# A change to a kernel

A Trainium2 kernel in raw Bass. Each change is traced through the code before it is run; then its result is given, and at the end why.

## The inputs

From the reference program:

~~~python
D_MODEL = 1024
BATCH = 1
SEQ = 512
DEPTH = 2
EPS = 1e-6
NEG_INF = -1e30
FORCED_SCORE = 1e9
NSA_HEADS = 8
NSA_KV_GROUPS = 2
NSA_HEAD_DIM = 64
CMP_BLOCK = 32
CMP_STRIDE = 16
CMP_HIDDEN = 256
SEL_BLOCK = 64
SEL_TOP_N = 16
WINDOW = 512
NSA_Q_BLOCK = 64
MLA_HEADS = 8
MLA_Q_RANK = 256
MLA_KV_RANK = 128
MLA_NOPE_DIM = 64
MLA_ROPE_DIM = 32
MLA_V_DIM = 64
ROPE_THETA = 10000.0
ATTN_Q_BLOCK = 128
REL_BUCKETS = 32
REL_MAX_DIST = 128
CONV_WIDTH = 3
D_FF = 2816
N_EXPERTS = 8
TOP_K = 2
D_FF_EXPERT = 1408
MOE_ROW_BLOCK = 256
NSA_Q_W = NSA_HEADS * NSA_HEAD_DIM
NSA_KV_W = NSA_KV_GROUPS * NSA_HEAD_DIM
NSA_GATE_W = NSA_HEADS * 3
EVEN_IN_SIZES = (NSA_Q_W,) + (NSA_KV_W,) * 6 + (NSA_GATE_W, MLA_Q_RANK, MLA_KV_RANK, MLA_ROPE_DIM)
EVEN_IN_W = sum(EVEN_IN_SIZES)
MIX_OUT_W = NSA_HEADS * NSA_HEAD_DIM + MLA_HEADS * MLA_V_DIM
CHUNK = 64
SSM_WIDTH = D_MODEL // 4
SSM_GROUP = 16
SSM_GROUPS = SSM_WIDTH // SSM_GROUP
SSM_STATE = 64
GMLP_WIDTH = D_MODEL // 4
def setup_inputs(seed=0):
    out = dict(first_inputs(seed))
    for name, value in second_inputs(seed + 1).items():
        if name != "x":
            out[name + "_2"] = value
    return out
def setup_inputs(seed=0):
    import zlib
    import numpy as np
    out = dict(_drawn_inputs(seed))
    spreads = {}
    factors = {'nsa_q_norm': 7.212,
     'nsa_k_norm': 3.805,
     'nsa_cmp_pos': 2.939,
     'mla_cq_norm': 3.705,
     'mla_ckv_norm': 3.895,
     'mla_q_norm': 4.744,
     'mla_k_norm': 5.407,
     'moe_b_router': 3.222,
     'attn_norm_g_2': 3.213,
     'ssm_a_re_2': 64.0,
     'ssm_a_im_2': 38.568,
     'ssm_log_dt_2': 40.048,
     'ssm_b_re_2': 53.88,
     'ssm_b_im_2': 53.64,
     'ssm_c_re_2': 54.096,
     'ssm_c_im_2': 54.704,
     'ssm_b_glu_2': 64.0,
     'gmlp_v_g_2': 8.0,
     'gmlp_b_s_2': 7.371,
     'q_norm_g_2': 8.0,
     'k_norm_g_2': 8.0,
     'lambda_k2_2': 3.829,
     'subln_g_2': 40.933,
     'ffn_norm_g_2': 4.272,
     'conv_b_2': 4.24}
    for name, (base, spread) in spreads.items():
        noise = np.random.default_rng([zlib.crc32(name.encode()), seed]).standard_normal(out[name].shape)
        drawn = base * np.exp(spread * noise) if base else spread * noise
        out[name] = jnp.asarray(drawn.astype(out[name].dtype))
    for name, factor in factors.items():
        out[name] = (out[name] * factor).astype(out[name].dtype)
    return out
~~~

## The kernel

This version passes the check below. Parts that the changes do not touch are left out, as marked.

~~~python
import math
from contextlib import ExitStack
import numpy as np
import concourse.bass as bass
from concourse import mybir
F32 = mybir.dt.float32
F32R = mybir.dt.float32r
I32 = mybir.dt.int32
U32 = mybir.dt.uint32
ALU = mybir.AluOpType
ACT = mybir.ActivationFunctionType
P = 128
T = 512
NT = T // P
D = 1024
KD = D // P
HN, DH = 8, 64
NC = 31
QK = 96
FF = 2816
KF = FF // P
NE, FE = 8, 1408
KE = FE // P
CAP = 160
TAIL = CAP - P
VECS = 544
PER_BANK = 512 // CAP
L2 = 2
# ... lines 29 to 31 left out
BUCKETS, MAX_DIST = 32, 128
REV = T + P
# ... lines 34 to 37 left out
UNITS = 3
ROUND = 12582912.0
TWO_PI_HI = 6.28125
# ... lines 41 to 53 stand in the diff
    def put(name, a):
        at, w = CONST[name]
        a = np.asarray(a, f)
        c[:a.shape[0], at:at + w] = a
    put("ident", np.eye(P))
    put("mean64", np.kron(np.eye(2), np.full((64, 64), 1 / 64)))
    put("mean256", np.full((P, P), 1 / 256))
    put("mean128", np.full((P, P), 1 / 128))
    put("mean96", np.full((QK, QK), f(1) / f(96)))
    rotm, rotd = np.zeros((QK, QK)), np.zeros((P, P))
    for m, start, half in ((rotm, 64, 16), (rotd, 0, 32), (rotd, 64, 32)):
# ... lines 65 to 94 left out
    put("linit", np.tile(li, (P, 1)))
    put("omli", np.tile(1 - li, (P, 1)))
# ... lines 97 to 102 left out
    t5 = np.zeros((BUCKETS + 1, REV), f)
    t5[bucket, np.arange(REV)] = 8.0
# ... lines 105 to 107 left out
def build(nc, A, out, upto=99):
    ctx = ExitStack()
    with ctx:
# ... lines 111 to 118 left out
        cst = sb("cst", CONSTS)
# ... lines 120 to 123 left out
        hid_r = turns.enter_context(nc.sbuf_tensor("hid_parts", [P, 2 * KE * T], F32R))
# ... lines 125 to 136 left out
        t5_dram = nc.dram_tensor("t5_skew", (P * HN * REV,), F32).ap()
        def region(base, *dims):
            n = int(np.prod(dims))
            ap = arena[:, base:base + n]
            if len(dims) == 2:
                return ap.rearrange("p (a b) -> p a b", a=dims[0])
            return ap
        def c(name):
            at, w = CONST[name]
            return cst[:, at:at + w]
# ... lines 147 to 153 left out
        band = region(4352, HN, T)
# ... lines 155 to 159 left out
        t5rows = region(8448, HN, REV)
        rowbuf = region(16640, 5, P)
        t5hot = region(17408, REV)
        relb = region(18048, 8)
        relw = region(18688, HN, P)
# ... lines 165 to 186 left out
        slotT = scat_r[:, 0:2 * D].rearrange("p (e b t) -> p e b t", e=2, b=2)
        y_hi = scat_r[:, 2 * D:4 * D].rearrange("p (b d) -> p b d", b=2)
        y_lo = scat_r[:, 4 * D:6 * D].rearrange("p (b d) -> p b d", b=2)
        hid_hi = hid_r[:, 0:KE * T].rearrange("p (k t) -> p k t", k=KE)
        hid_lo = hid_r[:, KE * T:2 * KE * T].rearrange("p (k t) -> p k t", k=KE)
        unit_buf = unit_r[:, :].rearrange("p (u a n) -> p u a n", u=UNITS, a=2)
        onehot = region(6 * D, NT, CAP)
        xg = region(6 * D + 640, KD, CAP)
        hidE = region(6 * D + 1920, KE, CAP)
        yT = region(6 * D + 3680, KD, CAP)
        sgE = region(6 * D + 4960, 2, CAP)
        xn4 = region(12544, NT, D)
        uT = region(0, 2, T)
        ugv = region(1024, NT, T)
        qD = region(3072, 4, T)
        kD = region(5120, 4, T)
        vD = region(7168, NT, T)
# ... lines 204 to 209 left out
        Bd = region(SCR, 2, D)
        Cd = region(SCR + 2048, 2, D)
# ... lines 212 to 227 left out
        ssq = small_cols(4)
        lnv = small_cols(4)
        rstd = small_cols(4)
# ... lines 231 to 263 left out
        def S(name):
            if name not in made:
                made[name] = ctx.enter_context(nc.semaphore(name))
            return made[name]
# ... lines 268 to 279 left out
        def filled_sem(key):
            return (over_filled if over(key) else bank_filled)[number[key] % BANKS], number[key] // BANKS + 1
        def bank(key):
            return psum[number[key] % BANKS]
        def wait_filled(eng, key):
            eng.wait_ge(*filled_sem(key))
            return bank(key)
        def drained_sem(key):
            return (over_drained if over(key) else bank_drained)[number[key] % BANKS]
        def wait_drained(eng, key):
            eng.wait_ge(drained_sem(key), number[key] // BANKS + 1)
# ... lines 291 to 385 left out
        for stage, us in (("a1", units1), ("a2_0", units2), ("a2_1", units2)):
            steps[stage] = (_n, [(u, t) for u in us for t in range(NT)])
            _n += len(us) * NT
        def bias_of(u, t):
            n = keys_of(u, t)
            if u["kind"] == "cmp":
                at = T - P + NC - P * t
                return band[:, u["h"], at:at + 16 * (n - 1) + 1:16]
            if u["kind"] in ("sel", "win"):
                return band[:, u["h"], T - n:T]
            return (c("bandm") if u["kind"] == "mla" else c("bandd"))[:, T - n:T]
        NORMS = ["ev_mix", "ev_ffn", "od_mix", "od_ffn", "at0", "ff0", "at1", "ff1"]
        norm_gain = {"ev_mix": ("ev_mix_norm", 0), "ev_ffn": ("ev_ffn_norm", 0), "od_mix": ("od_mix_norm", 0),
                     "od_ffn": ("od_ffn_norm", 0), "at0": ("attn_norm_g_2", 0), "at1": ("attn_norm_g_2", 8),
                     "ff0": ("ffn_norm_g_2", 0), "ff1": ("ffn_norm_g_2", 8)}
        norm_after = {"ev_ffn": "out1", "od_mix": "ffn1", "od_ffn": "out_od", "at0": f"moe{NE - 1}",
                      "ff0": "out2_0", "at1": "ffn2_0", "ff1": "out2_1"}
        SPLIT_NORMS = ["ev_ffn", "od_mix", "at0", "ff0", "at1", "ff1"]
        units = []
        unit_of = {}
        before_over = []
        last_down = {2: "out1", 3: "ffn1", 4: "out_od", 5: f"moe{NE - 1}", 6: "out2_0", 7: "ffn2_0",
# ... lines 408 to 413 stand in the diff
            def claim(key):
                n = tiles[over(key)]
                tiles[over(key)] += 1
                assert key not in number, key
                number[key] = n
                if n >= BANKS:
                    pe.wait_ge(drained_sem(key), n // BANKS)
                return psum[n % BANKS]
            def fill(ins, key):
                ins.then_inc(filled_sem(key)[0], 1)
            def chunk(*parts, over=False):
                queue, count = (over_chunks, landed_over) if over else (chunks, landed)
                slot = len(queue) % SLOTS
                count[slot] += 16 * len(parts)
                queue.append([slot, parts, None])
                pe.wait_ge((over_landed if over else slot_landed)[slot], count[slot])
                return ring[:, slot * SLOT:(slot + 1) * SLOT]
            splits = [0]
            def split_chunk(stage, *parts):
# ... lines 433 to 441 left out
                chunks.append([slot, parts, (S("units_split"), len(units))])
                return mine
            def unit(n):
                pe.wait_ge(S("units_split"), n + 1)
                return unit_buf[:, n % UNITS, 0, :], unit_buf[:, n % UNITS, 1, :]
            def matmul3(ps, a, b, start, stop):
                pe.matmul(ps, a[0], b[0], start=start, stop=False)
                pe.matmul(ps, a[0], b[1], start=False, stop=False)
                return pe.matmul(ps, a[1], b[0], start=False, stop=stop)
            def fmajor3(key, n):
                ps = claim(key)
                hi, lo = unit(n)
                for k in range(KD):
                    cut = slice(k * P, (k + 1) * P)
                    ins = matmul3(ps[:, :], (hi[:, cut], lo[:, cut]), (x_hi[:, k, :], x_lo[:, k, :]), k == 0,
                                  k == KD - 1)
                fill(ins, key)
# ... lines 459 to 487 stand in the diff
            def ffn3(stage, s, Wa, Wb, Wd):
                for half in range(2):
                    for j in range(KE * half, KE * (half + 1)):
# ... lines 491 to 498 stand in the diff
                ps = claim(key) if reuse is None else reuse
                for k in range(KD):
                    ins = pe.matmul(ps[rows_at:rows_at + m, 0:n], w[:, k * width + at:k * width + at + m],
                                    src[:, k, :], start=k == 0, stop=k == KD - 1)
                if reuse is None:
                    fill(ins, key)
# ... lines 505 to 507 left out
            def norm_stage(s):
                i = NORMS.index(s)
                for t in range(NT):
                    pe.wait_ge(S("xn_scaled"), NT * i + t + 1)
                    for half in range(2):
                        ps = claim(("nt", s, t, half))
# ... lines 514 to 552 left out
            def attention(stage):
                base, todo = steps[stage]
                for i in range(-3, len(todo)):
# ... lines 556 to 572 left out
                    if i >= 0:
# ... lines 574 to 583 left out
                        fill(ins, ("O", j))
            def turn_mix(s, src, tiles, first):
                for t in range(NT):
                    for half in range((tiles + 3) // 4):
                        ps = claim(("mt", s, t, half))
                        for k in range(min(4, tiles - 4 * half)):
                            kk = 4 * half + k
                            ins = pe.transpose(ps[:, k * P:(k + 1) * P], src[:, t, kk * P:(kk + 1) * P], c("ident"))
                        fill(ins, ("mt", s, t, half))
                wait_drained(pe, ("mt", s, NT - 1, (tiles + 3) // 4 - 1))
            def tmajor(s, kh, lhs, W, c0=0, halves=2):
                for n in range(halves):
                    ps = [claim(("dn", s, n, t)) for t in range(NT)]
                    for k0 in range(0, kh, 4):
# ... lines 598 to 610 stand in the diff
                            sem = S("over_rows_used" if o else "rows_used")
                            ins.then_inc(sem, 1)
                            (over_chunks if o else chunks)[-1][2] = (sem, used[o])
                        else:
                            release_by(("dn", s, n, NT - 1))
            used = [0, 0]
            def up_pairs(s, n_pairs, Wa, Wb, src=xnT, width=T, after_first=None):
                for j in range(n_pairs):
                    w = chunk((0, KD, P, Wa[:, j * P:(j + 1) * P]), (KD * P, KD, P, Wb[:, j * P:(j + 1) * P]),
                              over=s.startswith("over"))
                    fmajor(("up", s, j, 0), w, P, 0, P, src=src, n=width)
# ... lines 622 to 633 stand in the diff
                ps = claim(("vec", a))
                for r in range(a, b):
# ... lines 636 to 641 stand in the diff
                if name in ("q0", "q2"):
                    t0 = int(name[1])
                    parts = [(64 * (2 * (t - t0) + gr), KD, 64, W_in[:, 256 * gr + 64 * t:256 * gr + 64 * t + 64], 256)
                             for t in (t0, t0 + 1) for gr in range(2)]
                    mm1.w = chunk(*parts)
                    fmajor(key, mm1.w, 256, 0, P)
                elif name in ("q1", "q3"):
                    fmajor(key, mm1.w, 256, P, P, release=True)
                elif name == "ks":
# ... lines 651 to 658 left out
                elif name == "kw":
# ... lines 660 to 675 left out
                    chunks[ks_chunk][2] = filled_sem(key)
# ... lines 677 to 714 left out
                elif name[:2] == "mq":
                    h = int(name[2])
                    if h == 0:
# ... lines 718 to 726 left out
                        wait_drained(pe, ("g1", "cq", "raw", 1))
# ... lines 728 to 735 left out
                elif name[:2] == "mk":
                    h = int(name[2])
                    if h == 0:
                        wait_drained(pe, ("g1", "ckv", "raw", 0))
# ... lines 740 to 763 left out
            W = A["od_w_in"][0]
            for j in range(KD):
                us = pair_chunk("od", W[:, D + j * P:D + (j + 1) * P], W[:, 2 * D + j * P:2 * D + (j + 1) * P])
                fmajor3(("od", j, "c"), us[0])
                fmajor3(("od", j, "u"), us[1])
                if j % 2 == 1:
# ... lines 770 to 777 stand in the diff
            w = chunk((0, KD, 8, A["moe_w_router"][0]))
            ps = claim(("router",))
# ... lines 780 to 783 left out
            fill(ins, ("router",))
            release_by(("router",))
            ps = claim(("places",))
            pe.wait_ge(S("routed_ready"), 1)
            for t in range(NT):
                for a in range(t + 1):
                    pe.matmul(ps[:, t * 8:(t + 1) * 8], c("before" if a == t else "mean128"),
                              routed[:, a * 8:(a + 1) * 8], start=a == 0, stop=a == t)
            for t in range(NT):
                ins = pe.matmul(ps[:, 32:40], c("mean128"), routed[:, t * 8:(t + 1) * 8], start=t == 0,
# ... lines 794 to 835 left out
            for e in range(NE):
# ... lines 837 to 843 left out
                wait_drained(pe, ("up", f"moe{e}", KE - 1, 1))
# ... lines 845 to 862 left out
            with pe.If(n_tokens > CAP):
# ... lines 864 to 866 left out
                for e in range(NE):
                    up_pairs(f"over{e}", KE, A["moe_w_gate"][0, e], A["moe_w_up"][0, e])
                    wait_drained(pe, ("up", f"over{e}", KE - 1, 1))
                    tmajor(f"over{e}", KE, lambda k, e=e: hid[:, 11 * (e % 2) + k, :], A["moe_w_down"][0, e])
                for t in range(NT):
                    wait_drained(pe, ("dn", f"over{NE - 1}", 1, t))
            if upto <= 5:
                return
            for l in range(L2):
                norm_stage(f"at{l}")
                W = A["w_in_2"][l]
                us = pair_chunk(f"in{l}", W[:, 0:P], W[:, P:2 * P])
# ... lines 879 to 931 left out
                for t in range(NT):
# ... lines 933 to 937 left out
                    fill(ins, ("sgu", l, t))
                pe.wait_ge(S("rope_done"), 16 + 8 * (l + 1))
                wait_drained(pe, ("dn", f"vd{l}", 0, NT - 1))
# ... lines 941 to 948 left out
                if upto <= 7 + 2 * l:
                    return
# ... lines 951 to 957 stand in the diff
                    sp.wait_ge(*queue[n - SLOTS][2])
                for part in parts:
                    at, kn, w, src = part[:4]
                    pitch = part[4] if len(part) > 4 else w
                    base = slot * SLOT + (at if pitch != w else at)
                    if pitch == w:
                        dst = ring[:, base:base + kn * w].rearrange("p (k n) -> p k n", k=kn)
                    else:
                        dst = ring[:, slot * SLOT:slot * SLOT + kn * pitch].rearrange(
                            "p (k n) -> p k n", k=kn)[:, :, at:at + w]
                    sp.dma_start(dst, src.rearrange("(k p) n -> p k n", p=P)).then_inc(sems[slot], 16)
            for n in range(len(chunks) + 1):
                if n in before_over:
                    sp.wait_ge(S("most_ready"), 1)
                    n_tokens = sp.value_load(most_i[0:1, 0:1], min_val=0, max_val=T)
                    with sp.If(n_tokens > CAP):
                        for q in range(n - SLOTS, n):
                            sp.wait_ge(*chunks[q][2])
                        for q in range(len(over_chunks)):
                            load(over_chunks, q, over_landed)
                        for t in range(NT):
                            wait_drained(sp, ("dn", f"over{NE - 1}", 1, t))
                if n < len(chunks):
                    load(chunks, n, slot_landed)
            for t in range(NT):
                wait_drained(sp, ("dn", last_down, 1, t))
                sp.dma_start(out[0, t * P:(t + 1) * P, :], x[:, t, :]).then_inc(S("out_written"), 16)
            sp.wait_ge(S("out_written"), 16 * NT)
        @block.scalar
        def _(act):
            n_link = [0]
            def link(ins):
                n_link[0] += 1
                ins.then_inc(S("act_chain"), 1)
                act.wait_ge(S("act_chain"), n_link[0])
            def drain(ins, key):
# ... lines 994 to 1034 stand in the diff
                if len(dst.shape) == 3:
                    src = src.rearrange("p (k q) -> p k q", k=4)
                rounded[0] += 1
                act.activation(dst, src, ACT.Copy).then_inc(S("tile_rounded"), 1)
            def round_input(s, t):
                for half in range(2):
                    wait_drained(act, ("nt", s, t, half))
                    round_tile(x_hi[:, 4 * half:4 * half + 4, t * P:(t + 1) * P])
# ... lines 1043 to 1052 stand in the diff
                            act.activation(sq[0:g["rows"], sq_n[0] % 3, 0:g["w"]], ps[0:g["rows"], 0:g["w"]],
                                           ACT.Square).then_inc(S("squares_ready"), 1)
                            sq_n[0] += 1
                    if i >= 1:
# ... lines 1057 to 1062 left out
                        drain(act.activation(rt[0:r, n % 2, 0:w], ps[0:r, 0:w], ACT.Ln, bias=c("eps")[0:r]), key)
                        wait_drained(act, key)
                        act.activation(rt[0:r, n % 2, 0:w], rt[0:r, n % 2, 0:w], ACT.Exp, scale=-0.5)\
                           .then_inc(S("rms_ready"), 1)
                        rt_n[0] += 1
            def attention(stage):
                base, todo = steps[stage]
                for i in range(-2, len(todo)):
                    if i + 2 < len(todo):
# ... lines 1072 to 1077 left out
                        act.activation(p_buf[:, j % 3, 0:n], s_buf[:, j % 3, 0:n], ACT.Exp, scale=u["scale"],
                                       bias=nmx[:, j % 8:j % 8 + 1], accum_out=psumsum[:, j % 8:j % 8 + 1])\
                           .then_inc(S("probs_ready"), 1)
                    if 0 <= i + 1 < len(todo):
# ... lines 1082 to 1089 left out
                        drain(act.activation(pT_buf[0:w, j % 2, 0:kts * P], ps[0:w, 0:kts * P], ACT.Copy), ("T", j))
            def turn_mix(s, tiles, first):
                for t in range(NT):
                    for half in range((tiles + 3) // 4):
                        ps = wait_filled(act, ("mt", s, t, half))
                        n = min(4, tiles - 4 * half)
                        k0 = first + 4 * half
                        drain(act.activation(xnT[:, k0:k0 + n, t * P:(t + 1) * P],
# ... lines 1098 to 1104 stand in the diff
                            key = ("cz", kv, gr)
                            ps = wait_filled(act, key)
                            z = Z[:, 2 * kv + gr, :]
                            act.activation(z[0:64, :], ps[0:64, :], ACT.Copy)
                            drain(act.activation(z[64:128, 0:T - 1], ps[64:128, 1:T], ACT.Copy), key)
                elif g["name"] == "cq":
                    for t in range(NT):
                        ps = wait_filled(act, ("vs", t))
                        act.activation(vsw[:, t, :], ps[:, 0:256], ACT.Copy)
                        drain(act.activation(gat[:, t * 24:(t + 1) * 24], ps[:, 256:280], ACT.Sigmoid), ("vs", t))
                elif g["name"] == "kc":
                    ps = wait_filled(act, ("kr",))
                    drain(act.activation(krT[64:96, :], ps[64:96, :], ACT.Copy), ("kr",))
# ... lines 1118 to 1122 left out
                elif g["name"] == "mq0":
                    ps = wait_filled(act, ("vcr",))
                    drain(act.activation(vc[0:NC, :], ps[0:NC, 0:P], ACT.Copy), ("vcr",))
            normed(groups1, "g1", pre1)
            for t in range(NT):
                ps = wait_filled(act, ("vm", t))
                drain(act.activation(vm[:, t, :], ps[:, :], ACT.Copy), ("vm", t))
# ... lines 1130 to 1158 left out
            def round_od(j):
                for i in (j - 2, j - 1):
                    wait_drained(act, ("od", i, "b"))
                    round_tile(hid_hi[:, i, :])
            for j in range(KD):
# ... lines 1164 to 1167 left out
                drain(act.activation(cs[:, j % 2, :], ps[:, :], ACT.Copy), key)
# ... lines 1169 to 1175 left out
            act.activation(edl, dlt, ACT.Exp).then_inc(S("top2_exp"), 1)
            def gather(e):
                for k0 in range(0, KD, PER_BANK):
                    ps = wait_filled(act, ("xg", e, k0))
                    for k in range(k0, min(KD, k0 + PER_BANK)):
                        ins = act.activation(xg[:, k, :], ps[:, (k - k0) * CAP:(k - k0 + 1) * CAP], ACT.Copy,
                                             scale=vcol("od_ffn_norm", k))
                    drain(ins, ("xg", e, k0))
                if e >= 2:
                    wait_filled(act, ("dn", f"moe{e - 2}", 1, NT - 1))
                for b, w in ((0, P), (1, TAIL)):
                    ps = wait_filled(act, ("oh", e, b))
                    drain(act.activation(slotT[0:w, e % 2, b, :], ps[0:w, :], ACT.Copy), ("oh", e, b))
# ... lines 1189 to 1194 left out
            for e in range(NE):
# ... lines 1196 to 1198 left out
                for m0 in range(0, KD, PER_BANK):
                    n = min(KD, m0 + PER_BANK) - m0
                    ps = wait_filled(act, ("yt", e, m0))
                    drain(act.activation(yT[:, m0:m0 + n, :], ps[:, 0:n * CAP].rearrange("p (k n) -> p k n", k=n),
# ... lines 1203 to 1206 left out
            with act.If(n_tokens > CAP):
# ... lines 1208 to 1210 left out
                for t in range(NT):
                    wait_drained(act, ("dn", f"over{NE - 1}", 1, t))
            if upto <= 5:
                return
            for l in range(L2):
                norm_stage(f"at{l}")
                for a in range(2):
                    ps = wait_filled(act, ("u", l, a))
                    drain(act.activation(uT[:, a, :], ps[:, :], ACT.Copy), ("u", l, a))
                for s, dst in ((f"ugv{l}", ugv), (f"vd{l}", vD)):
                    for t in range(NT):
                        key = ("dn", s, 0, t)
                        ps = wait_filled(act, key)
                        drain(act.activation(dst[:, t, :], ps[:, :], ACT.Copy), key)
# ... lines 1225 to 1229 left out
                act.activation(s5("dtc"), dt, ACT.Copy).then_inc(S("s5_dt"), 1)
                act.wait_ge(S("s5_args"), l + 1)
                act.activation(s5("r"), re_dt, ACT.Exp).then_inc(S("s5_exp"), 1)
                act.activation(s5("sin"), s5("sarg"), ACT.Sin).then_inc(S("s5_exp"), 1)
                act.activation(s5("cos"), s5("carg"), ACT.Sin).then_inc(S("s5_exp"), 1)
                for m, dst in (("B", BT), ("C", CT)):
                    for half in range(4):
                        key = ("s5" + m, l, half)
                        ps = wait_filled(act, key)
                        drain(act.activation(dst[:, 4 * half:4 * half + 4, :],
                                             ps[:, :].rearrange("p (a b) -> p a b", a=4), ACT.Copy,
                                             scale=-1.0 if m == "C" and half >= 2 else 1.0), key)
                for a in range(2):
                    wait_drained(act, ("yp", l, 4 * a + 3))
                    act.activation(yg[:, a, :], yg[:, a, :], ACT.Gelu_apprx_tanh).then_inc(S("yg_ready"), 1)
                for m in range(2):
# ... lines 1246 to 1251 stand in the diff
                act.activation(s5("rstd"), lnv, ACT.Exp, scale=-0.5).then_inc(S("v_rms"), 1)
                ps = wait_filled(act, ("wt", l))
                drain(act.activation(wT, ps[:, :].rearrange("p (a b) -> p a b", a=4), ACT.Copy), ("wt", l))
                act.wait_ge(S("lam_sums"), l + 1)
                act.activation(lam[:, 2:4], lam[:, 0:2], ACT.Exp).then_inc(S("lam_exp"), 1)
# ... lines 1257 to 1264 left out
                link(act.activation(sub_l, sub_s, ACT.Ln, scale=1.0 / P, bias=c("eps")))
                act.activation(sub_r, sub_l, ACT.Exp, scale=-0.5).then_inc(S("sub_rms"), 1)
# ... lines 1267 to 1270 left out
                for half in range(2):
                    a0, a1 = KE * half, KE * (half + 1)
                    for j in range(a0, a1 + 2):
                        if j < a1:
                            n = KF * l + j
                            for a in range(2):
# ... lines 1277 to 1280 left out
                                act.activation(acc[:, 2 * a + n % 2, :], ps[:, :], ACT.Identity,
                                               scale=vcol("conv_w_2", 132 * l + 88 + f),
                                               bias=vcol("conv_b_2", 44 * l + f)).then_inc(S("tap2_done"), 1)
# ... lines 1284 to 1294 left out
        def _(pool):
# ... lines 1296 to 1298 left out
            def split(stage, most=None):
                while split_n[0] < len(units) and units[split_n[0]][0] == stage and most != 0:
# ... lines 1301 to 1305 left out
                    if n >= UNITS:
                        pool.wait_ge(*units[n - UNITS][3])
                    w = raw.shape[1]
                    hi, lo = unit_buf[:, n % UNITS, 0, 0:w], unit_buf[:, n % UNITS, 1, 0:w]
                    pool.tensor_scalar(hi, raw, 1.0, 1.0, ALU.mult, ALU.mult).then_inc(S("units_rounded"), 1)
                    pool.wait_ge(S("units_rounded"), n + 1)
                    pool.tensor_tensor(lo, raw, hi.bitcast(F32), ALU.subtract).then_inc(S("units_split"), 1)
            def rotary(groups, tag, every=None):
                for i, g in enumerate(groups):
                    if every and i % 2 == 0:
                        every(i)
                    if g["rot"]:
# ... lines 1318 to 1321 left out
                        wait_drained(pool, (tag, g["name"], "raw", 0))
                        if n >= 2:
                            pool.wait_ge(S("rope_done"), n - 1)
                        pool.tensor_tensor(b[0:r, n % 2, :], a[0:r, n % 2, :], c("cos" + g["rot"])[0:r, :], ALU.mult)\
                            .then_inc(S("cos_done"), 1)
            pool.wait_ge(S("consts_in"), 16)
            rotary(groups1, "g1")
            if upto <= 2:
                return
            wait_filled(pool, ("mt", "m1", NT - 1, 1))
            split("ffn1")
            split("od")
            if upto <= 4:
                return
            pool.dma_start(log_dt, A["ssm_log_dt_2"].rearrange("(a l) g -> a (l g)", a=1).broadcast_to([P, L2 * 16]))\
# ... lines 1337 to 1340 left out
            for l in range(L2):
# ... lines 1342 to 1380 left out
        def _(dve):
            n_link = [0]
            def link(ins):
                n_link[0] += 1
                ins.then_inc(S("dve_chain"), 1)
                dve.wait_ge(S("dve_chain"), n_link[0])
            def drain(ins, key):
                ins.then_inc(drained_sem(key), 1)
            link(dve.memset(relb[32:33, :], 1.0))
            dve.wait_ge(S("rel_in"), 32)
            dve.tensor_copy(relw[0:33, :, :], relb[0:33, :].unsqueeze(2).broadcast_to([33, 8, P]))\
               .then_inc(S("t5_in"), 1)
# ... lines 1393 to 1398 left out
            def next_whole(hi, lo):
                n = made_n[0]
                made_n[0] += 1
                waiting.append((n, hi, lo))
                return whole[:, n % 2, :]
            def rests(keep):
                while len(waiting) > keep:
                    n, hi, lo = waiting.pop(0)
# ... lines 1407 to 1410 left out
                    dve.tensor_tensor(lo, src, hi.bitcast(F32), ALU.subtract).then_inc(S("tile_split"), 1)
                    dve.wait_ge(S("tile_split"), n + 1)
# ... lines 1413 to 1463 left out
            def attention(stage, gate):
                base, todo = steps[stage]
                for i in range(-3, len(todo)):
                    if i + 3 < len(todo):
# ... lines 1468 to 1474 left out
                        drain(dve.tensor_tensor_reduce(out=s_buf[:, j % 3, 0:n], in0=ps[:, 0:n], in1=bias_of(u, t),
                                                       scale=1.0, scalar=-3e38, op0=ALU.add, op1=ALU.max,
                                                       accum_out=mx[:, j % 8:j % 8 + 1]), key)
                        wait_drained(dve, key)
                        dve.tensor_scalar(nmx[:, j % 8:j % 8 + 1], mx[:, j % 8:j % 8 + 1], -u["scale"], None, ALU.mult)\
# ... lines 1480 to 1497 left out
            def add_down(s, weight=None):
                for n in range(2):
                    for t in range(NT):
                        key = ("dn", s, n, t)
                        ps = wait_filled(dve, key)
                        xs = x[:, t, n * 512:(n + 1) * 512]
                        if weight is None:
                            drain(dve.tensor_tensor(xs, ps[:, :], xs, ALU.add), key)
                        else:
                            drain(dve.scalar_tensor_tensor(out=xs, in0=ps[:, :], scalar=weight(t), in1=xs,
# ... lines 1508 to 1513 stand in the diff
                        for gr in range(2):
                            z = Z[:, 2 * kv + gr, :].rearrange("p (c b two) -> p two b c", b=8, two=2)
# ... lines 1516 to 1524 left out
            dve.wait_ge(S("band_in"), 16 * HN)
# ... lines 1526 to 1556 left out
            for j in range(KD):
                wait_drained(dve, ("od", j, "c"))
                ps = wait_filled(dve, ("od", j, "u"))
                drain(dve.tensor_tensor(cu[:, j % 2, :], ps[:, :], cs[:, j % 2, :], ALU.mult), ("od", j, "u"))
                wait_drained(dve, ("od", j, "u"))
# ... lines 1562 to 1646 left out
            with dve.If(n_tokens > CAP):
                dve.tensor_scalar(wtmp, slot_of, float(CAP), None, ALU.is_ge).then_inc(S("over_weights"), 1)
# ... lines 1649 to 1669 left out
            for l in range(L2):
# ... lines 1671 to 1790 left out
                    dve.scalar_tensor_tensor(out=vn[:, t, :], in0=ugv[:, t, 256:512], scalar=s5("rstd")[:, t:t + 1],
                                             in1=vgain, op0=ALU.mult, op1=ALU.mult).then_inc(S("vn_ready"), 1)
                for a in range(2):
                    ins = dve.tensor_tensor_reduce(out=lamjunk[:, 64 * a:64 * a + 64], in0=lamrow[:, 2 * a, :], in1=lamrow[:, 2 * a + 1, :],
                                                   scale=1.0, scalar=0.0, op0=ALU.mult, op1=ALU.add,
# ... lines 1796 to 1856 left out
def kernel(**inputs):
# ... lines 1858 to 1861 left out
    arrays, A = {}, {}
    consts, t5 = shape_constants()
    named = [(n, _np.ascontiguousarray(inputs[n])) for n in _INS] + [("constants", consts), ("t5_table", t5)]
    for name, a in named:
        arrays[f"in_{name}"] = a
        A[name] = nc.dram_tensor(f"in_{name}", a.shape, mybir.dt.from_np(a.dtype), kind="ExternalInput").ap()
# ... lines 1868 to 1871 left out
~~~

## The check

Each version is built for the chip and then run in the instruction-level simulator with its race detector on. The run must end, and the outputs must be finite and agree with the reference within bounds. A version can fail by a data race, a semaphore race, a deadlock, NaN or inf, wrong values, a read of memory that it has not written, or a refusal by the build. The simulator fills memory that was never written with NaN and refuses most reads of bytes that still belong to an earlier tile.

## Change 1, to the kernel above

~~~diff
--- before.py
+++ after.py
@@ -41,13 +41,14 @@
 TWO_PI_LO = 2 * math.pi - 6.28125
 CONST = {}
 _at = 0
-for _name, _w in (("ident", P), ("mean64", P), ("mean256", P), ("mean128", P), ("mean96", QK),
+for _name, _w in (("ident", P), ("eps", 1), ("one", 1), ("mean64", P), ("mean256", P), ("mean128", P), ("mean96", QK),
                   ("rotm", QK), ("rotd", P), ("bandm", T), ("bandd", T), ("cosm", T), ("sinm", T),
                   ("cosd", T), ("sind", T), ("maskb", 64), ("maskc", 8), ("iota", CAP), ("before", P), ("rows31", 1),
-                  ("eps", 1), ("one", 1), ("linit", L2), ("omli", L2)):
+                  ("linit", L2), ("omli", L2)):
     CONST[_name] = (_at, _w)
     _at += _w
 CONSTS = _at
+EARLY = P + 2
 def shape_constants():
     f = np.float32
     c = np.zeros((P, CONSTS), f)
@@ -408,6 +409,7 @@
                      8: "out2_1"}.get(upto, "ffn2_1")
         def xn_of(s, t):
             return xn4[:, t, :] if s == "od_ffn" else xn[:, t % 2, :]
+        x_in = [S(f"x_in{t}") for t in range(NT)]
         block = ctx.enter_context(nc.Block())
         @block.tensor
         def _(pe):
@@ -459,29 +461,36 @@
                 units[n][3] = filled_sem(key)
             def pair_chunk(stage, Wa, Wb):
                 return split_chunk(stage, (0, KD, P, Wa), (KD * P, KD, P, Wb))
-            def tmajor3(stage, s, kh, a_hi, a_lo, W, c0=0, halves=2):
+            def order(k0, kn, kh):
+                steps_ = [(k, t) for k in range(k0, k0 + kn) for t in range(NT)]
+                return steps_ if k0 + kn < kh else sorted(steps_, key=lambda s_: s_[1])
+            def tmajor3(stage, s, kh, a_hi, a_lo, W, c0=0, halves=2, ready=None):
                 for n in range(halves):
                     ps = [claim(("dn", s, n, t)) for t in range(NT)]
                     for k0 in range(0, kh, 4):
                         kn = min(4, kh - k0)
                         us = split_chunk(stage, (0, kn, 512, W[k0 * P:(k0 + kn) * P, c0 + n * 512:c0 + (n + 1) * 512]))
-                        for k in range(k0, k0 + kn):
+                        parts = {}
+                        for k, t in order(k0, kn, kh):
                             u = us[(k - k0) // 2]
-                            if (k - k0) % 2 == 0:
-                                hi, lo = unit(u)
+                            if u not in parts:
+                                parts[u] = unit(u)
+                            if t == 0 and n == 0 and ready is not None:
+                                pe.wait_ge(S("tile_split"), ready + k + 1)
+                            hi, lo = parts[u]
                             cut = slice((k - k0) % 2 * 512, (k - k0) % 2 * 512 + 512)
-                            for t in range(NT):
-                                tk = slice(t * P, (t + 1) * P)
-                                ins = matmul3(ps[t][:, :], (a_hi[:, k, tk], a_lo[:, k, tk]),
-                                              (hi[:, cut], lo[:, cut]), k == 0, k == kh - 1)
-                                if k == kh - 1:
-                                    fill(ins, ("dn", s, n, t))
+                            tk = slice(t * P, (t + 1) * P)
+                            ins = matmul3(ps[t][:, :], (a_hi[:, k, tk], a_lo[:, k, tk]),
+                                          (hi[:, cut], lo[:, cut]), k == 0, k == kh - 1)
                             if k == kh - 1:
-                                units[u][3] = filled_sem(("dn", s, n, NT - 1))
-                            elif (k - k0) % 2 == 1:
+                                fill(ins, ("dn", s, n, t))
+                            elif k0 + kn < kh and (k - k0) % 2 == 1 and t == NT - 1:
                                 used[0] += 1
                                 ins.then_inc(S("rows_used"), 1)
                                 units[u][3] = (S("rows_used"), used[0])
+                        if k0 + kn == kh:
+                            for u in us:
+                                units[u][3] = filled_sem(("dn", s, n, NT - 1))
             def wait_splits(n):
                 splits[0] += n
                 pe.wait_ge(S("tile_split"), splits[0])
@@ -491,8 +500,9 @@
                         us = pair_chunk(stage, Wa[:, j * P:(j + 1) * P], Wb[:, j * P:(j + 1) * P])
                         for a in range(2):
                             fmajor3(("up", s, j, a), us[a])
-                    wait_splits(KE)
-                    tmajor3(stage, s + "_half" * (1 - half), KE, hid_hi, hid_lo, Wd[KE * half * P:KE * (half + 1) * P])
+                    tmajor3(stage, s + "_half" * (1 - half), KE, hid_hi, hid_lo, Wd[KE * half * P:KE * (half + 1) * P],
+                            ready=splits[0])
+                    splits[0] += KE
             def release_by(key, back=1):
                 (over_chunks if over(key) else chunks)[-back][2] = filled_sem(key)
             def fmajor(key, w, width, at, m, release=False, rows_at=0, reuse=None, src=xnT, n=T):
@@ -598,13 +608,12 @@
                         kn = min(4, kh - k0)
                         w = chunk((0, kn, 512, W[k0 * P:(k0 + kn) * P, c0 + n * 512:c0 + (n + 1) * 512]),
                                   over=s.startswith("over"))
-                        for k in range(k0, k0 + kn):
-                            for t in range(NT):
-                                ins = pe.matmul(ps[t][:, :], lhs(k)[:, t * P:(t + 1) * P],
-                                                w[:, (k - k0) * 512:(k - k0 + 1) * 512],
-                                                start=k == 0, stop=k == kh - 1)
-                                if k == kh - 1:
-                                    fill(ins, ("dn", s, n, t))
+                        for k, t in order(k0, kn, kh):
+                            ins = pe.matmul(ps[t][:, :], lhs(k)[:, t * P:(t + 1) * P],
+                                            w[:, (k - k0) * 512:(k - k0 + 1) * 512],
+                                            start=k == 0, stop=k == kh - 1)
+                            if k == kh - 1:
+                                fill(ins, ("dn", s, n, t))
                         if k0 + kn < kh:
                             o = s.startswith("over")
                             used[o] += 1
@@ -622,12 +631,6 @@
                     fmajor(("up", s, j, 1), w[:, KD * P:], P, 0, P, release=True, src=src, n=width)
                     if j == 0 and after_first:
                         after_first()
-            pe.wait_ge(S("t5_in"), 1)
-            for h in range(HN):
-                for a, w in ((0, 512), (512, REV - 512)):
-                    ps = claim(("t5", h, a))
-                    fill(pe.matmul(ps[:, 0:w], relw[0:33, h, :], t5hot[0:33, a:a + w], start=True, stop=True),
-                         ("t5", h, a))
             pe.wait_ge(S("rows_in"), rows_total)
             pe.wait_ge(S("consts_in"), 16)
             for a, b in ((0, 4), (4, 5)):
@@ -636,6 +639,13 @@
                     ins = pe.transpose(ps[:, (r - a) * P:(r - a + 1) * P], rowbuf[:, r, :], c("ident"))
                 fill(ins, ("vec", a))
             norm_stage("ev_mix")
+            pe.wait_ge(S("t5_in"), 1)
+            for h in range(HN):
+                for a, w in ((0, 512), (512, REV - 512)):
+                    ps = claim(("t5", h, a))
+                    fill(pe.matmul(ps[:, 0:w], relw[0:33, h, :], t5hot[0:33, a:a + w], start=True, stop=True),
+                         ("t5", h, a))
+            pe.wait_ge(S("consts_in"), 32)
             def mm1(g):
                 name = g["name"]
                 key = ("g1", name, "raw", 0)
@@ -770,8 +780,8 @@
                     us = pair_chunk("od", W[:, (j - 1) * P:j * P], W[:, j * P:(j + 1) * P])
                     fmajor3(("od", j - 1, "b"), us[0])
                     fmajor3(("od", j, "b"), us[1])
-            wait_splits(KD)
-            tmajor3("od", "out_od", KD, hid_hi, hid_lo, A["od_w_out"][0])
+            tmajor3("od", "out_od", KD, hid_hi, hid_lo, A["od_w_out"][0], ready=splits[0])
+            splits[0] += KD
             if upto <= 4:
                 return
             norm_stage("od_ffn")
@@ -951,7 +961,7 @@
         @block.sync
         def _(sp):
             for t in range(NT):
-                sp.dma_start(x[:, t, :], A["x"][0, t * P:(t + 1) * P, :]).then_inc(S("x_in"), 16)
+                sp.dma_start(x[:, t, :], A["x"][0, t * P:(t + 1) * P, :]).then_inc(x_in[t], 16)
             def load(queue, n, sems):
                 slot, parts, _ = queue[n]
                 if n >= SLOTS:
@@ -994,41 +1004,38 @@
                 ins.then_inc(drained_sem(key), 1)
             act.dma_start(relb[0:32, :], A["rel_bias"]).then_inc(S("rel_in"), 16)
             act.dma_start(t5hot[0:33, :], A["t5_table"]).then_inc(S("rel_in"), 16)
-            act.dma_start(cst[:, :], A["constants"]).then_inc(S("consts_in"), 16)
+            act.dma_start(cst[:, 0:EARLY], A["constants"][:, 0:EARLY]).then_inc(S("consts_in"), 16)
             act.wait_ge(S("rowbuf_clear"), 1)
             for dst, src in row_pieces():
                 act.dma_start(dst, src).then_inc(S("rows_in"), 16)
-            for h in range(HN):
-                for a, w in ((0, 512), (512, REV - 512)):
-                    ps = wait_filled(act, ("t5", h, a))
-                    drain(act.activation(t5rows[:, h, a:a + w], ps[:, 0:w], ACT.Copy), ("t5", h, a))
-            wait_drained(act, ("t5", HN - 1, 512))
-            act.dma_start(t5_dram.rearrange("(p n) -> p n", p=P), t5rows.rearrange("p h n -> p (h n)"))\
-               .then_inc(S("t5_out"), 16)
-            act.wait_ge(S("t5_out"), 16)
-            skew = t5_dram[P - 1:P - 1 + P * (HN * REV - 1)].rearrange("(p n) -> p n", p=P)
-            for h in range(HN):
-                act.dma_start(band[:, h, :], skew[:, h * REV:h * REV + T]).then_inc(S("band_in"), 16)
+            act.dma_start(cst[:, EARLY:], A["constants"][:, EARLY:]).then_inc(S("consts_in"), 16)
+            def ln_exp_table():
+                act.preload_act_table_set("natural_log_exp_and_others")
             def norm_stage(s):
                 i = NORMS.index(s)
                 if i == 0:
-                    act.wait_ge(S("x_in"), 16 * NT)
                     act.wait_ge(S("consts_in"), 16)
+                ln_exp_table()
+                def scaled(t):
+                    act.activation(xn_of(s, t), x[:, t, :], ACT.Copy, scale=rstd[:, t:t + 1])\
+                       .then_inc(S("xn_scaled"), 1)
+                ahead = NT if s == "od_ffn" else 2
                 for t in range(NT):
                     if i:
                         wait_drained(act, ("dn", norm_after[s], 1, t))
+                    else:
+                        act.wait_ge(x_in[t], 16)
                     link(act.activation(junk, x[:, t, :], ACT.Square, accum_out=ssq[:, t:t + 1]))
-                link(act.activation(lnv, ssq, ACT.Ln, scale=1.0 / D, bias=c("eps")))
-                link(act.activation(rstd, lnv, ACT.Exp, scale=-0.5))
-                for t in range(NT):
-                    if t >= 2:
+                    link(act.activation(lnv[:, t:t + 1], ssq[:, t:t + 1], ACT.Ln, scale=1.0 / D, bias=c("eps")))
+                    link(act.activation(rstd[:, t:t + 1], lnv[:, t:t + 1], ACT.Exp, scale=-0.5))
+                    if t < ahead:
+                        scaled(t)
+                for t in range(2, NT + 2):
+                    if ahead <= t < NT:
                         wait_filled(act, ("nt", s, t - 2, 1))
-                    act.activation(xn_of(s, t), x[:, t, :], ACT.Copy, scale=rstd[:, t:t + 1])\
-                       .then_inc(S("xn_scaled"), 1)
-                    if s in SPLIT_NORMS and t:
-                        round_input(s, t - 1)
-                if s in SPLIT_NORMS:
-                    round_input(s, NT - 1)
+                        scaled(t)
+                    if s in SPLIT_NORMS:
+                        round_input(s, t - 2)
             rounded = [0]
             def round_tile(dst):
                 src = whole[:, rounded[0] % 2, :]
@@ -1043,10 +1050,13 @@
             sq_n = [0]
             rt_n = [0]
             def normed(groups, tag, pre):
+                ln_exp_table()
                 for i in range(len(groups) + 1):
                     if i < len(groups):
                         g = groups[i]
                         pre(g)
+                        if g["name"] in ("cq", "kc"):
+                            ln_exp_table()
                         for a in range(g["raws"]):
                             key = (tag, g["name"], "raw", a)
                             ps = wait_filled(act, key)
@@ -1098,7 +1108,19 @@
                                              ps[:, 0:n * P].rearrange("p (k q) -> p k q", k=n), ACT.Copy),
                               ("mt", s, t, half))
             norm_stage("ev_mix")
+            for h in range(HN):
+                for a, w in ((0, 512), (512, REV - 512)):
+                    ps = wait_filled(act, ("t5", h, a))
+                    drain(act.activation(t5rows[:, h, a:a + w], ps[:, 0:w], ACT.Copy), ("t5", h, a))
+            wait_drained(act, ("t5", HN - 1, 512))
+            act.dma_start(t5_dram.rearrange("(p n) -> p n", p=P), t5rows.rearrange("p h n -> p (h n)"))\
+               .then_inc(S("t5_out"), 16)
             def pre1(g):
+                if g["name"] == "ckv":
+                    act.wait_ge(S("t5_out"), 16)
+                    skew = t5_dram[P - 1:P - 1 + P * (HN * REV - 1)].rearrange("(p n) -> p n", p=P)
+                    for h in range(HN):
+                        act.dma_start(band[:, h, :], skew[:, h * REV:h * REV + T]).then_inc(S("band_in"), 16)
                 if g["name"] == "kw":
                     for kv in range(2):
                         for gr in range(2):
@@ -1246,6 +1268,7 @@
                     ps = wait_filled(act, ("glu", l, m))
                     drain(act.activation(sgl[:, m, :], ps[:, :], ACT.Sigmoid, bias=vcol("ssm_b_glu_2", 2 * l + m)),
                           ("glu", l, m))
+                ln_exp_table()
                 for t in range(NT):
                     link(act.activation(s5("junk"), ugv[:, t, 256:512], ACT.Square, accum_out=ssq[:, t:t + 1]))
                 link(act.activation(lnv, ssq, ACT.Ln, scale=1.0 / 256, bias=c("eps")))
@@ -1508,6 +1531,8 @@
                                                            op0=ALU.mult, op1=ALU.add), key)
             norm_stage("ev_mix")
             def pre1(g):
+                if g["name"] == "mq0":
+                    dve.wait_ge(S("t5_out"), 16)
                 if g["name"] == "cq":
                     wait_drained(dve, ("cz", 1, 1))
                     for kv in range(2):
~~~

### Trace

1. Diff by hunk.
 - CONST: `eps` and `one` move behind `ident`; `EARLY = P + 2` = 130 columns.
 - `x_in`: four semaphores `x_in0..3`.
 - `order`, `tmajor3`: the last k group runs t-major; per-tile `tile_split` waits through `ready`; unit release moves to the group's end.
 - `ffn3`, od: `wait_splits` gives way to `ready=splits[0]` plus a later count.
 - `tmajor`: the same order.
 - PE start: the t5 matmuls move behind `norm_stage("ev_mix")`; new wait `consts_in` 32.
 - sync: `x_in[t]`.
 - ACT start: constants in two DMAs, both on `consts_in`; t5 evacuation moved; per-tile Ln/Exp; earlier `scaled`.
 - `ln_exp_table` calls; `pre1` issues the band DMAs at `ckv`; the DVE waits `t5_out` at `mq0`.

2. Layout. `_at` gives ident 0:128, eps 128, one 129, mean64 130 onward. `cst[:, 0:EARLY]` covers exactly ident, eps and one; `cst[:, EARLY:]` the rest. `put` goes by name, so the values follow. Total width is unchanged. The two destinations are disjoint.

3. Who reads late constants after only a 16 wait? PE's vec transposes and norm use `c("ident")`, early. ACT's norm uses `c("eps")`, early. Pool waits `consts_in` 16 and then reads `c("cos" + g["rot"])`, late. In front of it stands `wait_drained(pool, (tag, g["name"], "raw", 0))`; that bank is drained after PE's `mm1` fill, which follows `pe.wait_ge(S("consts_in"), 32)`. So the data is ordered there by a chain. DVE readers of late constants before attention are left out.

4. Which increments can satisfy `wait_ge(consts_in, 16)`? ACT issues the early DMA `.then_inc(S("consts_in"), 16)`, then `act.wait_ge(S("rowbuf_clear"), 1)`, the row pieces, and then the late DMA `.then_inc(S("consts_in"), 16)`. No wait on `consts_in` stands between them. `rowbuf_clear` is not an increment of the first DMA, and the row pieces are not waited on by ACT. Both constants DMAs can be in flight together.

5. Run it by hand. With early complete on 10 engines, the semaphore stands at 10; the late DMA's engines add 6, giving 16. The 16 waits of ACT (`if i == 0`) and Pool then pass with part of ident/eps not landed. The Trainium skill's DMA page states exactly this: two DMAs in flight that share a semaphore can let the first threshold pass early, and completion is not FIFO per issuing engine. PE does wait `rows_in` for `rows_total` first. ACT's wait has no such companion. Wait 32 is the full total and is sound. Before the change there was one increment of 16, so the same wait was unambiguous. This is a wait that different increments can meet.

6. Does `x_in` have the same problem? `x_in[t]` has one DMA each and one wait at 16 each; ACT reads x tile t only behind it. That form is clean, in contrast to `consts_in`. The printed waits for `rel_in` 32 and `band_in` 16*HN use the full total.

7. `order` for kh = 11: k0 = 0: k 0..3, each with t 0..3; k0 = 4 likewise; k0 = 8, kn = 3: sorted gives t=0: k 8, 9, 10, then t=1, and so on. Each bank gets start at k = 0 and stop at k = 10; fills come in t order. Banks are separate, so interleaving does not mix groups. Units in the last group: u0 for k 8, 9 and u1 for k 10. Both are held until `dn` t=3. Pool splitting u1 needs u1-3 free, a unit of the preceding groups, released by `rows_used` at t = 3. No cycle.

8. `ready`: in the first half, k = 0, t = 0 waits `ready+1`; k = 10, t = 0 waits `ready+11`. Later t of that k come behind in PE's queue. n = 1 reuses tiles already waited for. `splits[0] += KE` keeps the next base. The DVE does `wait_ge(S("tile_split"), n + 1)` after each increment, so counts come in order. Bank claims before those waits ask only for keys eight numbers back, which the consumers drain independently of the new claims.

9. `norm_stage` on ACT: ahead = 2: scaled(0), scaled(1); t=2 waits `nt` 0 half 1, scaled(2), round 0; t=3 waits `nt` 1, scaled(3), round 1; t=4 round 2; t=5 round 3. All four tiles are rounded, and xn slot t%2 is rewritten only after its transposes fill. PE's `nt` banks were last held by drained `dn` keys. Each Ln and Exp reads a linked column. With od_ffn, ahead = 4 and xn4 has four slots, so no slot is reused; other tenants of that region are in left-out lines.

10. t5: PE claims 16 banks after the norm and ACT drains them after its own norm, so both sides agree. `t5_out` is issued after `wait_drained` of the last key; by `ckv` ACT waits 16, then reads DRAM. The only DMA on `t5_out` is that one. The DVE's `mq0` wait guards reuse of t5rows; writers before `mq0` are left out, as are aliases of relw and t5hot during the norm. The table preload takes the set the Trainium skill lists as holding exp and ln.

11. Weighing. Orders, counts and unit releases close. What stays open is step 5: three engines wait for 16 on a semaphore that two unordered DMAs each raise by 16, and this is met at the very start. With the data itself it could also show as a race on `cst`, but the ambiguous wait comes first. The forecast is a semaphore race on `consts_in`; the remaining chance of a pass is that the detector takes DMAs of one queue as ordered.

Verdict before the run: it fails with a semaphore race (chance of passing: 24 in 100).

### Result

The version failed with a semaphore race.

~~~text
SemaphoreRace: Activation (I-17865) increments semaphore 147:consts_in from 16 to 32 and is not ordered after Pool (I-21350)'s wait for it >= 16, which can be met by Activation (I-17832) (incremented it to 16) and also by this update: on hardware the wait may pass after either.
~~~

## Trying a fix

Step 5 found this: the message sets the late constants increment, I-17865 (16 to 32), against Pool's wait, I-21350, with I-17832 the early one. The late increment must be ordered after the early one; a wait on ACT before issue serves Pool, PE and ACT alike.

~~~diff
--- before.py
+++ after.py
@@ -1009,4 +1009,5 @@
             for dst, src in row_pieces():
                 act.dma_start(dst, src).then_inc(S("rows_in"), 16)
+            act.wait_ge(S("consts_in"), 16)
             act.dma_start(cst[:, EARLY:], A["constants"][:, EARLY:]).then_inc(S("consts_in"), 16)
             def ln_exp_table():
~~~

The late DMA is now issued only after all 16 early increments, so each wait for 16 means that the early columns landed, and 32 still means both. The early DMA needs nothing from the late one, so no cycle arises, and no semaphore is added. Late columns still reach Pool through PE's wait for 32. The remaining risk is a hidden data race: relw, t5hot and t5rows now live longer, and their aliases are left out. Chance of passing: 73 in 100.

The patched version failed with a data race.

~~~text
RaceCondition: Single-core race (core 0)
WRITE(arena) without proper synchronization with prior op READ(unit_parts) which is PE instruction #3560, but this WRITE is only synchronized with PE instructions through #3551.
Prior Instruction I-4700 :  PE Matmult out=[dt.float32@bank2_set:[[512, 128], [1, 512]]] in=[dt.float32r@unit_parts_set:[[6144, 128], [1, 512]], dt.float32r@hid_parts_set+9088:[[11264, 128], [1, 128]]] start_tensor_calc=False stop_tensor_calc=False tile_size=(128, 128) tile_position=(0, 0) 
Current Instruction I-19219 : ACT Activation wait:S[act_chain]>=45 out=[dt.float32@arena_set+14592:[[26880, 128], [1, 1024]]] in=[dt.float32@x_set+2048:[[4096, 128], [1, 1024]], 0, dt.float32@small_set+10:[[638, 128], [1, 1]], 0] func=ActivationFunctionType.Copy  update:S[xn_scaled]++1
~~~

### A second try, on top of the first

The semaphore race is gone; a data race that it hid now shows. Offset 14592 is 12544 + 2 * 1024, so ACT's Copy writes `xn4[:, 2, :]` for `od_ffn`. PE #3560 reads `hid_parts` at 9088 = 5632 + 6 * 512 + 384: the low part, k = 6, t = 3 of `out_od`. The bytes of `unit_parts` thus overlap that part of the arena. Under `order`, the last group runs t by t, and ACT has waited only for tile 2's drain, PE through #3551. With `ahead = NT`, `scaled(t)` stands inside the drain loop; formerly every write followed all four drains. The writes to `xn4` can be put behind tile 3's drain; the squares and `rstd` may stay early. `xn` has two slots elsewhere and drew no message.

~~~diff
--- before.py
+++ after.py
@@ -1030,5 +1030,8 @@
                     link(act.activation(lnv[:, t:t + 1], ssq[:, t:t + 1], ACT.Ln, scale=1.0 / D, bias=c("eps")))
                     link(act.activation(rstd[:, t:t + 1], lnv[:, t:t + 1], ACT.Exp, scale=-0.5))
-                    if t < ahead:
+                    if t < ahead and s != "od_ffn":
+                        scaled(t)
+                if s == "od_ffn":
+                    for t in range(NT):
                         scaled(t)
                 for t in range(2, NT + 2):
~~~

For `od_ffn` all four writes now follow the drain of tile 3, hence every `out_od` matmul, as before the change. Each tile has its own slot, and `xn_scaled` still counts four in order, so PE's waits hold. ACT needs nothing new from PE, so no cycle arises. The main risk is a later norm, such as `at0` or `ff0`, whose early `xn` writes may meet bytes that PE still reads; that region is left out. Chance of passing: 72 in 100.

The patched version passed the check.

The run confirms that both races are gone; the patched version was not run on a chip. It cures both faults but adds more order than needed: the late load could have taken its own semaphore, so the first try's "must be ordered after the early one" is too strong. The data race named only `xn4[:, 2, :]`, while the writes of tiles 0 and 1 now wait for tile 3's drain too; the lines that would show whether these two may stay early are left out. That norm gives up writing `xn4` between drains; its per-tile squares and `rstd` stay. The early `xn` writes of other norms passed.

## Why change 1 failed

A wait for a count proves the DMA increments it counts only if every increment it does not count is ordered after the wait, or after the increments it counted. The first message states the case; before the change a single constants DMA gave the only 16.

On a chip ACT's `eps` is exposed by its own wait for 16. Pool's cos reads are also held by `wait_drained(pool, (tag, g["name"], "raw", 0))`, behind PE's wait for 32, so the harm likely falls on ACT (not run).

The second fault has another rule: bytes shared by two buffers may be rewritten only after the last reader of the old contents. A drained tile proves the matmuls up to its fill and none behind it. Formerly all four drains stood before the first write.

The trace in hindsight. The forecast was right. Steps 4 and 5 decided it: two increments of 16, no `consts_in` wait between them, and waits for 16. The result settles step 11's doubt: this pair of DMAs on one queue is not taken as ordered with the wait.

Step 11's "What stays open is step 5" is false: step 9 had left open the other tenants of the `xn4` region, and there the second fault lay. The first try's run settles it: `xn4` at its place shares bytes with `unit_parts`. Step 7 saw the t-major last group and step 9 the four early writes, but neither joined them. The patched version keeps the order of step 7 and changes step 9's norm code for `od_ffn` alone.

In step 10, "PE claims 16 banks" is a slip: `HN` = 8 heads with two pieces each make 16 claims, and PSUM has 8 banks, so banks are reused. Step 9's "last held by drained `dn` keys" is false for `ev_mix`: in the printed PE code only the two `("vec", a)` claims come before that norm, so its `nt` banks were fresh or held by `vec` keys. Step 9's "All four tiles are rounded" holds only for the norms in `SPLIT_NORMS`, which leave out `ev_mix` and `od_ffn`. Step 8 on bank draining rested partly on left-out lines.

To carry over. When one DMA is split into two on the same semaphore, recheck every wait that used the old total: an intermediate threshold can be met by either transfer unless the second is ordered after the wait or after the first transfer's increments. When writes move ahead of a wait, recheck which buffers share their bytes and who still reads them.
